# A change to a kernel

A Trainium2 kernel in raw Bass. Each change is traced through the code before it is run; then its result is given, and at the end why.

## The inputs

From the reference program:

~~~python
D_MODEL = 1024
BATCH = 1
SEQ = 512
DEPTH = 1
PLE_DIM = 256
D_MIX = D_MODEL
D_SSM = D_MIX // 2
SSM_GROUP = 16
N_SSM_GROUPS = D_SSM // SSM_GROUP
SSM_STATE = 64
D_SGU = D_MIX - D_SSM
SGU_CHUNK = 128
N_SGU_HEADS = 4
SGU_HEAD_DIM = D_SGU // N_SGU_HEADS
D_IN = D_SSM + 2 * D_SGU
PEER_HEADS = 8
PEER_NKEYS = 128
PEER_NEXPERTS = PEER_NKEYS * PEER_NKEYS
PEER_TOPK = 16
PEER_HALF = 128
PEER_QDIM = 2 * PEER_HALF
PEER_BLOCK = 128
EPS = 1e-6
_first_inputs = first_inputs
_narrow_inputs = first_inputs
DEPTH_2 = 2
N_META = 16
GRID_W = 64
BLOCK = 128
FRONT_PAD = BLOCK - N_META
D_FF = 4 * D_MODEL
A_HEADS = 4
A_DK = 128
A_DV = 128
A_CHUNK = 64
A_CONV = 5
A_QKW = A_HEADS * A_DK
A_VW = A_HEADS * A_DV
B_HEADS = 8
B_KV = 2
B_HD = 64
B_WIN = 128
B_QW = B_HEADS * B_HD
B_KVW = B_KV * B_HD
C_HEADS = 8
C_KV = 2
C_HD = 128
C_QW = C_HEADS * C_HD
C_KVW = C_KV * C_HD
ROPE_THETA = 10000.0
MIX_AB = A_VW + B_QW
IN_AB = sum(AB_SIZES)
IN_C = C_QW + 2 * C_KVW
def setup_inputs(seed=0):
    out = dict(first_inputs(seed))
    for name, value in second_inputs(seed + 1).items():
        if name != "x":
            out[name + "_2"] = value
    return out
def setup_inputs(seed=0):
    import zlib
    import numpy as np
    out = dict(_drawn_inputs(seed))
    spreads = {}
    factors = {'s5_a_re': 4.34,
     'attn_norm_g_2': 3.61,
     'a_out_norm_g_2': 7.008,
     'b_q_norm_g_2': 8.0,
     'b_k_norm_g_2': 8.0,
     'b_sink_2': 8.0,
     'c_q_norm_g_2': 8.0,
     'c_k_norm_g_2': 8.0}
    for name, (base, spread) in spreads.items():
        noise = np.random.default_rng([zlib.crc32(name.encode()), seed]).standard_normal(out[name].shape)
        drawn = base * np.exp(spread * noise) if base else spread * noise
        out[name] = __import__('jax').numpy.asarray(drawn.astype(out[name].dtype))
    for name, factor in factors.items():
        out[name] = (out[name] * factor).astype(out[name].dtype)
    return out
~~~

## The kernel

This version passes the check below. Parts that the changes do not touch are left out, as marked.

~~~python
from contextlib import ExitStack
import concourse.bass as bass
import numpy as np
from concourse import mybir
ALU = mybir.AluOpType
ACT = mybir.ActivationFunctionType
AX = mybir.AxisListType
F32 = mybir.dt.float32
F32R = mybir.dt.float32r
U32 = mybir.dt.uint32
P = 128
D = 1024
NB = 4
NH = 8
TOPK = 16
HK = NH * TOPK
EPS = 1e-6
RND = 12582912.0
TWO_PI = 6.283185
INV_2PI = 0.15915494309189535
LOW = -3.0e38
NT = 528
META = 16
CH = [(0, 106), (106, 106), (212, 106), (318, 106), (424, 104)]
HALF = [(0, 264), (264, 264)]
LEVELS = [1, 2, 4, 8, 16, 32, 64]
def level_masks():
    i = np.arange(P)[:, None]
    j = np.arange(P)[None, :]
    out = []
    for s in LEVELS:
        out.append(((i // (2 * s) == j // (2 * s)) & ((i // s) % 2 == 1) & ((j // s) % 2 == 0)).astype(np.float32))
    return out
def constants():
# ... lines 35 to 65 left out
    col = np.concatenate([np.arange(META) - META, np.tile(np.arange(64), rows)]).astype(f)
# ... lines 67 to 78 left out
def pack(parts):
    offs, at = {}, 0
    for name, a in parts.items():
        offs[name] = (at, a.shape[1])
        at += a.shape[1]
    whole = np.zeros((P, at), np.float32)
    for name, a in parts.items():
        whole[:a.shape[0], offs[name][0]:offs[name][0] + a.shape[1]] = a
    return whole, offs
class Tally:
    def __init__(self):
        self.n = {}
    def up(self, sem):
        self.n[id(sem)] = self.n.get(id(sem), 0) + 1
        return sem, 1
    def now(self, sem):
        return sem, self.n[id(sem)]
    def next(self, sem, few=1):
        self.n[id(sem)] = self.n.get(id(sem), 0) + few
        return sem, self.n[id(sem)]
RING = 6
NDG = 3
NQ = 2
NW = 4
NS = 3
NWIN = 2
NAT = 6
FRONT_STEPS = 76
TAIL_STEPS = 10
SETUP_STEPS = 7
# ... lines 109 to 111 left out
    def step(streams):
        while streams:
            name, total = streams[0]
            if taken.get(name, 0) < total:
                order.append(name)
                taken[name] = taken.get(name, 0) + 1
                return
            del streams[0]
    def heads(blk):
        return (taken.get(("front", blk), 0) - 35) // 5
# ... lines 122 to 164 left out
def build(nc, I, cst1, cst2, out, offs1, offs2):
    ctx = ExitStack()
    with ctx:
        emit(nc, ctx, I, cst1, cst2, out, offs1, offs2)
def emit(nc, ctx, I, cst1, cst2, out, offs1, offs2):
    ap = I
    def sem(name):
        return ctx.enter_context(nc.semaphore(name))
    def sbuf(stack, name, shape, dt=F32):
        return stack.enter_context(nc.sbuf_tensor(name, shape, dt))
    def twin(stack, name, shape):
        with ExitStack() as first:
            a = sbuf(first, name + "_value", shape)
        return a, sbuf(stack, name, shape)
    PS = ctx.enter_context(nc.psum_tensor("PS", [P, 8, 512], F32))
    bank = [PS[:, i, :] for i in range(8)]
    BIGr, BIG = twin(ctx, "BIG", [P, 8 * 1536])
    hT = BIG[:, 0:8 * NT].rearrange("p (k t) -> p k t", k=8)
    def early(stack, tag=""):
        e = {"C": sbuf(stack, tag + "C2", [P, cst2.shape[1]])}
        e["vec"] = sbuf(stack, tag + "vec2", [P, 104])
        e["bc"] = sbuf(stack, tag + "bc2", [P, 32])
        e["wr"] = sbuf(stack, tag + "wr", [P, 4, 8, P])
        e["w16"] = sbuf(stack, tag + "w16", [P, 8, 16])
        e["w16H"] = sbuf(stack, tag + "w16H", [P, 2, P])
        e["uHv"], e["uH"] = twin(stack, tag + "uH", [P, 8 * NT])
        return e
# ... lines 192 to 195 left out
    BT = sbuf(st, "BT", [P, 2, 4, P])
    CT = sbuf(st, "CT", [P, 2, 16, 32])
# ... lines 198 to 207 left out
    def cs(name, rows=P):
        a, w = offs1[name]
        return C1[0:rows, a:a + w]
    ident, ones = cs("ident"), cs("ones")
    X = sbuf(st, "X", [P, NB, D])
# ... lines 213 to 227 left out
    def vp(c, w):
        return vec[:, c:c + w].unsqueeze(2).to_broadcast([P, w, P])
    def f4(a):
        return a.rearrange("p (j t) -> p j t", t=P)
# ... lines 232 to 237 left out
    F = X[:, 1:3, :].rearrange("p a (j t) -> p (a j) t", t=P)
# ... lines 239 to 248 left out
    def turned(j):
        return [f4(rot[(i + 2 * j) % 4]) for i in range(4)]
    def qT(h):
        return W4[:, 2, 512 * (h % 2):512 * (h % 2) + 256]
    def q_bank(h):
        return bank[2 if h % 2 == 0 else 5]
    def bu_banks(j):
        return (bank[2], bank[3]) if j % 2 == 0 else (bank[4], bank[0])
# ... lines 257 to 268 left out
    dve = sem("dve_steps")
    var, root, rinv = sem("var"), sem("root"), sem("rinv")
# ... lines 271 to 285 left out
    E = early(st2, "held_")
# ... lines 287 to 290 left out
    R = BIG[:, 8448:8976]
    sq = [BIG[:, 8976:9504], BIG[:, 9504:10032]]
    qB = BIG[:, 10032:12144].rearrange("p (j t) -> p j t", j=4)
    vr2 = BIG[:, 12144:12272]
    GD, GW = twin(st2, "GW", [P, NS * 2048])
# ... lines 296 to 311 left out
        def __init__(self, whole):
            self.whole, self.at = whole, 0
        def __call__(self, shape):
            size = int(np.prod(shape[1:]))
            a = self.whole[:, self.at:self.at + size]
            self.at += size
            return a.rearrange("p (a b) -> p a b", b=shape[-1])
    ds = ExitStack()
    in_gd, in_uh = Place(GD), Place(E["uHv"])
    WD = []
# ... lines 322 to 350 left out
    def cs2(name, rows=P):
        a, w = offs2[name]
        return C2[0:rows, a:a + w]
    ident2, ones2 = cs2("ident"), cs2("ones")
    share = cs2("share")
    lm = [cs2("lm")[:, P * i:P * i + P] for i in range(7)]
    lmT = [cs2("lmT")[:, P * i:P * i + P] for i in range(7)]
    TOK = [(0, META)] + [(META + P * i, P) for i in range(4)]
    def r(a):
        return a.bitcast(F32R)
    class Span:
        def __init__(self, c0, w, parts, few):
            self.c0, self.w, self.parts, self.few = c0, w, parts, few
            self.cuts = range(c0, c0 + w * parts, few)
            self.halves = [(c0 + w * a, w) for a in range(parts)]
            self.order = [(0, x, a) for a in range(parts) for x in range(2)] + [(1, 0, a) for a in range(parts)]
        def out(self, i):
            return 2 * (i % 2) if self.parts == 2 else (0, 2, 1, 3)[i % 4]
        def cut(self, a):
            return a[:, self.c0:self.c0 + self.parts * self.w]
        def two(self, a):
            return self.cut(a).rearrange("p (a t) -> p a t", a=self.parts)
        def pair(self, b, rows=P):
            return PS[0:rows, b:b + self.parts, 0:self.w]
        def row_sums(self, i):
            c = i * self.few
            return PS[:, 4 + c // self.w, c % self.w:c % self.w + self.few]
    ALL, LATE = Span(0, 264, 2, 88), Span(META, 512, 1, P)
    def row(m, width):
        return cs2("sel")[:, 9 - m:9 - m + width]
    def back(m, width):
        return ident2[0:width, m:m + 1].to_broadcast([width, P])
# ... lines 383 to 389 left out
    def cols(w, c0):
        return w[:, :, c0:c0 + P]
    def mlp_weights(l):
        return [w for half in range(2) for w in
                [cols(ff1[l], P * m) for m in range(16 * half, 16 * half + 16)] +
                [ff2[l][:, 8 * q:8 * q + 8, P * m:P * m + P] for m in range(8) for q in (2 * half, 2 * half + 1)]]
    C_ORDER = (8, 9, 10, 11, 0, 1, 2, 3, 4, 5, 6, 7)
# ... lines 397 to 400 left out
    BEFORE_DELTA = 22
# ... lines 402 to 407 left out
    n_sq, n_sum, n_u, n_hi, lo_v, lo_g = (sem("n_" + x) for x in ("sq", "sum", "u", "high", "low_v", "low_g"))
    n_acc = sem("n_added")
# ... lines 410 to 437 left out
    def first_loads(e):
        e.dma_start(X[:, 0, :], xv[0]).then_inc(d_x0, 16)
        e.dma_start(C1[:, :], cst1).then_inc(d_v, 16)
        for at, src, rows in vec_rows:
            e.dma_start(vr[at:at + rows, :], src).then_inc(d_v, 16)
        e.dma_start(ldt, flat(ap["s5_log_dt"]).rearrange("(t g) -> g t", g=2),
                    allow_slow_non_contiguous=True).then_inc(d_v, 16)
# ... lines 445 to 458 left out
    def query_weight(e, i):
        if i < 16 * NB:
            m, slot = i % 16, i % NQ
            if i >= NQ:
                e.wait_ge(r_q, i - NQ + 1)
            e.dma_start(wqr[:, slot], wqv[:, :, m * P:(m + 1) * P]).then_inc(d_q[slot], 16)
# ... lines 465 to 486 left out
    def slot_free(e, i):
        j = i - RING
        if j < 0:
            return
        blk, k = j // 256, j % 256
        if k < HK:
            e.wait_ge(e_dot, HK * blk + k + 1)
        elif k % 2:
            e.wait_ge(e_pv, 64 * blk + (k - HK) // 2 + 1)
        else:
            e.wait_ge(e_ax, 64 * blk + (k - HK) // 2 + 1)
    def first_pool(e):
        for blk in range(NB):
            for k in range(2 * HK):
                i = 256 * blk + k
                if k < HK and k % TOPK == 0:
                    e.wait_ge(r_idx, NH * blk + k // TOPK + 1)
                slot_free(e, i)
                e.indirect_dma_start(
                    out=ring[:, i % RING, :], out_offset=None, in_=rows_u if k < HK else rows_v,
                    in_offset=bass.IndirectOffsetOnAxis(ap=eidx[:, blk % 2, k % HK:k % HK + 1], axis=0),
                ).then_inc(d_r[i % RING], 16)
    def row_there(i):
        return d_r[i % RING], 16 * (i // RING + 1)
    def turn(e, bk, src, n=4, at=0):
        for k in range(n):
            ins = e.transpose(bk[:, k * P:(k + 1) * P], src[:, (at + k) * P:(at + k + 1) * P], ident)
        return ins
# ... lines 515 to 539 left out
    def drive(e, n, j):
        for a, bk in enumerate(bu_banks(j)):
            for q in range(4):
                ins = e.matmul(bk[:, q * P:(q + 1) * P], BT[32 * j:32 * j + 32, a, q, :], xsT[32 * j:32 * j + 32, q, :],
                               start=True, stop=True)
        ins.then_inc(*n.up(f_bu))
    def project(e, lhs, half, first):
        for k in range(4):
            for c in range(2):
                ins = e.matmul(bank[first + c], lhs[:, k, :], w_out[:, 4 * half + k, 512 * c:512 * c + 512],
                               start=(k == 0), stop=(k == 3))
        return ins
    def front_tensor(e, n, blk):
# ... lines 553 to 555 left out
        yield
        turn(e, bank[1], xn, at=4).then_inc(*n.up(f_xTp))
        yield
        e.wait_ge(f_xT, 2 * blk + 1)
# ... lines 560 to 628 left out
        for half in range(2):
            turn(e, bank[half], hs, at=4 * half).then_inc(*n.up(r_hTp))
        yield
        for h in range(NH):
# ... lines 633 to 654 left out
    def expert_sum(e, n, blk, k):
        if k % 2:
            i = k // 2
            e.wait_ge(*row_there(256 * blk + HK + k))
            e.wait_ge(e_dg, 64 * blk + i + 1)
            for c in range(2):
                ins = e.matmul(bank[6 + c], dg[:, i % NDG, :], ring[:, (256 * blk + HK + k) % RING, 512 * c:512 * c + 512],
                               start=(k == 1), stop=(k == HK - 1))
            ins.then_inc(*n.up(e_pv))
    def meta_tensor(e, n):
        e.wait_ge(r_gate, NB)
        e.wait_ge(d_p, 48)
        for k in range(8):
            ins = e.transpose(bank[3][:, k * 16:k * 16 + 16], met[:, k * P:(k + 1) * P], ident[0:16, 0:16])
        ins.then_inc(*n.up(s_tp))
# ... lines 670 to 682 left out
    def tail_tensor(e, n, blk):
        e.wait_ge(e_x, blk + 1)
        for half in range(2):
            if blk:
                e.wait_ge(t_hT, 2 * blk - 1 + half)
            turn(e, bank[half], X[:, blk, :], at=4 * half).then_inc(*n.up(t_xTp))
            yield
        e.wait_ge(t_xT, 2 * blk + 2)
# ... lines 691 to 702 left out
        for half in range(2):
            turn(e, bank[half], W4[:, 2, :], at=4 * half).then_inc(*n.up(t_hTp))
            yield
    def first_tensor(e):
# ... lines 707 to 723 left out
    def sqrt(e, n, a):
        e.wait_ge(*n.next(var))
        e.activation(a, a, ACT.Sqrt).then_inc(*n.up(root))
    q16 = lambda i: tk[:, 16 * i:16 * i + 16]
# ... lines 728 to 812 left out
    def keep_hn(e, n, blk):
        e.wait_ge(r_hs, blk + 1)
        if blk:
            e.wait_ge(e_dot, HK * blk)
        e.copy(hn[:, :], hs).then_inc(*n.up(e_hn))
    def diagonal(e, n, blk, i):
        if i < 64:
            if i >= NDG:
                e.wait_ge(e_pv, 64 * blk + i - NDG + 1)
            e.mul(dg[:, i % NDG, :], ident, gact[:, 2 * i + 1:2 * i + 2]).then_inc(*n.up(e_dg))
    def weigh_scalar(e, n, blk):
        e.wait_ge(e_dot, HK * (blk + 1))
        e.activation(gact[:, :], act[:, :], ACT.Gelu).then_inc(*n.up(e_gelu))
        e.wait_ge(e_gact, blk + 1)
        for i in range(NDG - 1):
            diagonal(e, n, blk, i)
    def meta_scalar(e, n):
        e.wait_ge(s_tp, 10)
        e.copy(hT[:, :, 0:16], bank[3][:, 0:P].rearrange("p (k t) -> p k t", t=16)).then_inc(*n.up(t_met))
    def project_scalar(e, n, blk):
        e.wait_ge(t_pTp, blk + 1)
        e.copy(pT, bank[5][:, 0:256]).then_inc(*n.up(t_pT))
        yield
# ... lines 836 to 860 left out
    def first_scalar(e):
# ... lines 862 to 879 left out
        return n
    def inverse_root(e, n, dst, src, width):
        e.tensor_scalar(dst, src, 1.0 / width, EPS, ALU.mult, ALU.add).then_inc(*n.up(var))
        e.wait_ge(*n.next(root))
        e.reciprocal(dst, dst).then_inc(*n.up(rinv))
    def setup_vector(e, n):
        def own(ins):
            ins.then_inc(*n.up(dve))
            e.wait_ge(*n.now(dve))
# ... lines 889 to 954 left out
    def front_vector(e, n, blk):
        Xb = X[:, blk, :]
        up, now, nxt = n.up, n.now, n.next
        def mixed(first, scale):
            for c in range(2):
                ins = e.scalar_tensor_tensor(Xb[:, 512 * c:512 * c + 512], bank[first + c], scale,
                                             Xb[:, 512 * c:512 * c + 512], ALU.mult, ALU.add)
            return ins
# ... lines 963 to 982 left out
        e.wait_ge(*now(dve))
        e.tensor_scalar(lr, mv[:, :, 1], EPS, None, ALU.add).then_inc(*up(var))
        e.wait_ge(*nxt(root))
        e.reciprocal(lr, lr).then_inc(*up(rinv))
# ... lines 987 to 1013 left out
        for j in range(4):
# ... lines 1015 to 1035 left out
            for q in range(4):
                for a, src, dst in ((0, x1, x2), (1, x3, x4)):
                    ins = e.tensor_tensor_scan(dst[:, q, :], magv[:, 4 * q + j:4 * q + j + 1].to_broadcast([P, P]),
                                               src[:, q, :], carry[:, a, 4 * q + j:4 * q + j + 1], ALU.mult, ALU.add)
            ins.then_inc(*up(dve))
            yield
# ... lines 1042 to 1089 left out
        for h in range(NH):
# ... lines 1091 to 1122 left out
            e.wait_ge(*now(dve))
            e.tensor_scalar(iab[:, 0], ci, 4, None, ALU.logical_shift_right)
            e.tensor_scalar(iab[:, 1], ci, 15, None, ALU.bitwise_and).then_inc(*up(dve))
            e.wait_ge(*now(dve))
            e.tensor_copy(iabf, iab).then_inc(*up(dve))
# ... lines 1128 to 1153 left out
    def expert_dot(e, n, blk, k):
        i = 256 * blk + k
        row = ring[:, i % RING, :]
        e.wait_ge(*row_there(i))
        if k == 0:
            e.wait_ge(e_hn, blk + 1)
        e.tensor_tensor_reduce(row, row, hn[:, :], 1.0, 0.0, ALU.mult, ALU.add, act[:, k:k + 1]).then_inc(*n.up(e_dot))
    def weigh_vector(e, n, blk):
        e.wait_ge(*n.next(e_gelu))
        e.wait_ge(r_gate, blk + 1)
        e.tensor_tensor(gact[:, :], gact[:, :], gate[:, blk % 2, :], ALU.mult).then_inc(*n.up(e_gact))
        e.wait_ge(*n.now(e_gact))
    def expert_add(e, n, blk, k):
        if k % 2 == 0:
            i = 256 * blk + HK + k
            e.wait_ge(*row_there(i))
            if k:
                e.wait_ge(*n.now(e_ax))
            e.scalar_tensor_tensor(X[:, blk, :], ring[:, i % RING, :], gact[:, k:k + 1], X[:, blk, :],
                                   ALU.mult, ALU.add).then_inc(*n.up(e_ax))
    def experts_done(e, n, blk):
        e.wait_ge(e_pv, 64 * (blk + 1))
        e.wait_ge(*n.now(e_ax))
        for c in range(2):
            ins = e.tensor_tensor(X[:, blk, 512 * c:512 * c + 512], X[:, blk, 512 * c:512 * c + 512], bank[6 + c], ALU.add)
        ins.then_inc(*n.up(e_x))
    def tail_vector(e, n, blk):
        Xb = X[:, blk, :]
        up, now, nxt = n.up, n.now, n.next
# ... lines 1183 to 1238 left out
    def load_weight(e, i):
        slot, src = i % NW, weights[i]
        if i >= NW:
            e.wait_ge(w_lo, i - NW + 1)
        if pieces[i] == 2:
            for a in range(2):
                e.dma_start(wr[:, slot, :, 64 * a:64 * a + 64], src[:, :, a, :]).then_inc(d_f[slot], 16)
        else:
            e.dma_start(wr[:, slot], src).then_inc(d_f[slot], 16)
    def second_loads(e):
        e.dma_start(C2[:, :], cst2).then_inc(d_c2, 16)
        for at, src, rows, c0, c1 in vec2_rows:
            e.dma_start(vr2[at:at + rows, c0:c1], src).then_inc(d_c2, 16)
        for c0, name in ((0, "a_log_2"), (8, "dt_bias_2")):
            e.dma_start(bc[:, c0:c0 + 8], ap[name].rearrange("l d h -> (l d h)").partition_broadcast(P)).then_inc(d_c2, 16)
        e.dma_start(bc[:, 16:24], ap["b_sink_2"].rearrange("l h -> (l h)").partition_broadcast(P)).then_inc(d_c2, 16)
        e.dma_start(w16[:, :, :], win[:, :, 2048:2064]).then_inc(d_c2, 16)
        for i in range(NW):
            load_weight(e, i)
    def second_sync(e):
        for i in range(NW, len(weights)):
            load_weight(e, i)
        ov = out.rearrange("o (b p) d -> (o b) p d", p=P)
        for i in range(4):
            e.wait_ge(o_v, i + 1)
            e.wait_ge(o_a, i + 1)
            e.dma_start(ov[i], ot[:, i, :]).then_inc(d_o, 16)
        e.wait_ge(d_o, 64)
    INV_NORM0, INV_L2, INV_WIN, INV_AB, INV_MLP0, INV_C, INV_K, INV_Q, INV_MLP1 = range(29, 38)
    XP = [0, 25, 51, 77, 103]
    XV = [0, 13, 27, 41, 55]
    X_END = XV[4] + 13
    HEADS = [(t, h) for t in range(5) for h in range(8)]
    def mixer_order():
        order = []
        window = 0
        for i in range(125):
            order += [("delta", 0), ("delta", 1)]
            upto = 8 * (len(HEADS) // NWIN) * (i + 1) // 125
            for _ in range(upto - window):
                order += [("window", j) for j in range(NWIN)]
            window = upto
        return order
    def window_shape(t):
        tiles = [m for m in (t - 1, t, t + 1) if 1 <= m <= 4]
        return tiles, len(tiles) * P, TOK[tiles[0]][0]
    def delta_tensor(e, n, d):
        w_ = WD[d]
        up = n.up
        A, B, Cb = (bank[3 * d + i] for i in range(3))
        incl = cs2("tri") if d == 0 else cs2("triT")
        after = cs2("striT") if d == 0 else cs2("stri")
        for s in range(5):
# ... lines 1292 to 1294 left out
            g = bg[0:c, i, 0, 8 + 4 * d:12 + 4 * d]
            v4 = lambda a: a[0:c, :, 0:c]
            first, last = s == 0, s == 4
            if s:
# ... lines 1299 to 1368 left out
    def window_tensor(e, n, i):
        bk = bank[6 + i]
        up = n.up
        s_all, pt = wsc[:, i, :], wPT[:, i]
        for q, (t, h) in enumerate(HEADS[i::NWIN]):
# ... lines 1374 to 1388 left out
            e.wait_ge(y_act[i], 3 * q + 2)
            for m in range(len(tiles)):
                e.transpose(bk[:, m * P:m * P + qn], s[:, m * P:(m + 1) * P], ident2[0:qn, 0:qn])
            e.transpose(bk[0:META, 3 * P:3 * P + qn], s[:, WK:WK + META], ident2[0:qn, 0:qn]).then_inc(*up(y_pe[i]))
# ... lines 1393 to 1401 left out
    def second_tensor(e, n):
        up, now, nxt = n.up, n.now, n.next
        freed = {0: None, 1: None, 2: None, 3: None}
        count = {"out": 1, "unit": 0, "wide": 0}
        def gemm(operands, reader, sp=ALL):
            b = sp.out(count["out"])
            count["out"] += 1
            if freed[b]:
                e.wait_ge(*freed[b])
            freed[b] = nxt(reader)
            if sp.parts == 2:
                freed[b + 1] = freed[b]
            for q, src in enumerate(operands):
                i = count["unit"]
                count["unit"] += 1
                e.wait_ge(w_lo, i + 1)
                hi, lo = r(wH[i % NS]), r(wL[i % NS])
                for k in range(8):
                    x_hi, x_lo, ready = src[k]
                    if ready:
                        e.wait_ge(*ready)
                    first, last = q == 0 and k == 0, q == len(operands) - 1 and k == 7
                    for w_, x_, a in sp.order:
                        c0, w = sp.halves[a]
                        ins = e.matmul(bank[b + a][:, 0:w], (hi, lo)[w_][:, k * P:(k + 1) * P], (x_hi, x_lo)[x_][:, c0:c0 + w],
                                       start=(first and w_ == 0 and x_ == 0), stop=(last and w_ == 1))
                ins.then_inc(*up(g_done))
            return b
        def sums(lhs, src, first, last, sp=ALL):
            e.wait_ge(*nxt(n_sq))
            rows = lhs.shape[1]
            for a, (c0, w) in enumerate(sp.halves):
                ins = e.matmul(bank[4 + a][0:rows, 0:w], lhs, src[:, c0:c0 + w], start=first, stop=last)
            ins.then_inc(*up(n_sum))
        def wide_free():
            if count["wide"]:
                e.wait_ge(s_done, count["wide"])
            count["wide"] += 1
        def spread(lhs, rows):
            wide_free()
            for a, (c0, w) in enumerate(ALL.halves):
                ins = e.matmul(bank[6 + a][:, 0:w], lhs, rows[:, c0:c0 + w], start=True, stop=True)
            ins.then_inc(*up(s_sp))
        def normed():
            return [(r(uH[:, k, :]), r(uL[:, k, :]), nxt(lo_v if k % 2 else lo_g)) for k in range(8)]
        def waited(operands):
            return [(hi, lo, None) for hi, lo, _ in operands]
        def norm(inverted, sp=ALL):
            w = sp.few
            for src, ready, at in ((R, nxt(n_acc, 6), 300), (sq[1], nxt(n_sq, 8), 310)):
                e.wait_ge(*ready)
                for i, c0 in enumerate(sp.cuts):
                    ins = e.matmul(bank[5][0:w, at + i:at + i + 1], src[:, c0:c0 + w], share, start=True, stop=True)
            ins.then_inc(*up(n_sum))
            e.wait_ge(rinv, inverted)
            for i in range(len(sp.cuts)):
                ins = e.matmul(sp.row_sums(i), vec2[0:w, 98 + i:99 + i].to_broadcast([w, P]), ident2[0:w, 0:w], start=True, stop=True)
            ins.then_inc(*up(n_sum))
            return normed()
        def residual(operands, sp=ALL):
            for m in range(8):
                gemm(operands if m == 0 else [waited(o) for o in operands], h_res, sp)
        def mlp(last):
            sp = LATE if last else ALL
            ops = norm(INV_MLP1 if last else INV_MLP0, sp)
            for half in range(2):
                for m in range(16):
                    gemm([ops], m_val, sp)
                    ops = waited(ops)
                hops = [(r(hid[:, 0, m, :]), r(hid[:, 1, m, :]), nxt(lo_g)) for m in range(16)]
                residual([hops[0:8], hops[8:16]], sp)
        e.wait_ge(t_hT, 2 * NB)
        e.wait_ge(d_c2, 240)
        wide_free()
        e.transpose(bank[6][:, 0:97], vr2[0:97, :], ident2[0:97, 0:97]).then_inc(*up(s_vecp))
        ops = norm(INV_NORM0)
        e.wait_ge(n_w16, 2)
        for k in range(8):
            hi, lo, ready = ops[k]
            e.wait_ge(*ready)
            for a, (c0, w) in enumerate(ALL.halves):
                for z, (w_, x_) in enumerate(((0, hi), (0, lo), (1, hi))):
                    ins = e.matmul(bank[a][0:16, 0:w], r(w16H[:, w_, 16 * k:16 * k + 16]), x_[:, c0:c0 + w],
                                   start=(k == 0 and z == 0), stop=(k == 7 and z == 2))
        ins.then_inc(*up(b_tp))
        freed[0] = freed[1] = (b_copy, 1)
        ops = waited(ops)
        def l2(i):
            if i == 0:
                e.wait_ge(rinv, INV_L2)
                e.wait_ge(b_copy, 2)
            spread(back(i, 8), nrm[0:8, 0, :])
        for m in range(12):
            gemm([ops], c_raw)
            if m >= 10:
                l2(m - 10)
            if 1 <= m <= 8:
                sums(row(m - 1, 8), sq[(m - 1) % 2], m == 1, m == 8)
            if m == 1:
                e.wait_ge(b_copy, 1)
# ... lines 1502 to 1505 left out
        for m in range(6):
            gemm([ops], w_raw)
            l2(2 + m)
            if m:
                if m == 1:
                    e.wait_ge(rinv, INV_L2)
                sums(cs2("sel64")[:, 10 - 2 * m:20 - 2 * m], sq[(m - 1) % 2], m == 1, m == 5)
        e.wait_ge(w_raw, 6)
        e.wait_ge(s_done, count["wide"])
        for i, (c0, w) in enumerate(TOK):
# ... lines 1516 to 1536 left out
        for h in range(4):
            sums(row(h, 4), sq[h % 2], h == 0, h == 3)
        for i in range(NWIN):
            e.wait_ge(y_out[i], len(HEADS) // NWIN)
        e.wait_ge(rinv, INV_AB)
        for h in range(4):
# ... lines 1543 to 1547 left out
        def rope(m):
            e.wait_ge(c_x, C_ORDER.index(m) + 1)
            spread(cs2("rot"), qk[:, m, :])
        for i, m in enumerate(C_ORDER):
            gemm([ops], c_x)
            ops = waited(ops)
            if i in (1, 2):
                sums(row(i - 1, 2), sq[(m - 1) % 2], i == 1, i == 2)
                rope(m - 1)
            if i in (4, 5):
# ... lines 1558 to 1565 left out
            if 1 <= m <= 7:
                sums(row(m - 1, 8), sq[(m - 1) % 2], m == 1, False)
                rope(m - 1)
        sums(row(7, 8), sq[1], False, True)
        rope(7)
        e.wait_ge(rope_a, 1)
        wide_free()
        for i, (c0, w) in enumerate(TOK[1:]):
# ... lines 1574 to 1577 left out
        TILES = [(h, i) for h in range(8) for i in range(4)]
        for t in range(len(TILES) + 3):
            if t < len(TILES):
                h, i = TILES[t]
                q0, qn = TOK[1 + i]
# ... lines 1583 to 1588 left out
            u = t - 2
            if 0 <= u < len(TILES):
                e.wait_ge(a_p, u + 1)
                if u:
# ... lines 1593 to 1596 left out
            u = t - 3
            if 0 <= u < len(TILES):
                h = TILES[u][0]
                e.wait_ge(a_pT, u + 1)
# ... lines 1601 to 1616 left out
    def delta_scalar(e, n, d):
        w_ = WD[d]
        up = n.up
        A, B, Cb = (bank[3 * d + i] for i in range(3))
        for s in range(5):
            i = s if d == 0 else 4 - s
            c0, c = CH[i]
            pe, dv = XP[s], XV[s]
            v4 = lambda a: a[0:c, :, 0:c]
            heads = lambda bk, w, rows=P: bk[0:rows, 0:4 * w].rearrange("p (h t) -> p h t", h=4)
            gc, sfx, egc, esf = (w_["c"][0:c, k, 0:4] for k in range(4))
            e.wait_ge(x_dve[d], dv + 1)
# ... lines 1629 to 1656 left out
    def window_scalar(e, n, i):
        bk = bank[6 + i]
        up = n.up
        pt = wPT[:, i]
        for q, (t, h) in enumerate(HEADS[i::NWIN]):
# ... lines 1662 to 1664 left out
            s, nm, dn = wsc[0:qn, i, :], wsw[0:qn, i, 0:1], wsw[0:qn, i, 1:2]
            yield
            yield
            e.wait_ge(y_dve[i], 2 * q + 1)
            e.activation(s[:, 0:W1], s[:, 0:W1], ACT.Exp, bias=nm, accum_out=dn).then_inc(*up(y_act[i]))
            yield
            e.wait_ge(y_dve[i], 2 * q + 2)
            e.mul(s[:, 0:W1 - 1], s[:, 0:W1 - 1], dn).then_inc(*up(y_act[i]))
            yield
            yield
            e.wait_ge(y_pe[i], 3 * q + 2)
            e.copy(pt[:, 0:len(tiles), 0:qn], bk[:, 0:len(tiles) * P].rearrange("p (m t) -> p m t", t=P)[:, :, 0:qn])
            e.copy(pt[0:META, 3, 0:qn], bk[0:META, 3 * P:3 * P + qn]).then_inc(*up(y_act[i]))
            yield
            yield
            yield
    def second_scalar(e, n):
        up, now, nxt = n.up, n.now, n.next
        count = {"split": 0, "unit": 0, "out": 0, "sq": 0, "norm": 0}
        limit = [BEFORE_DELTA]
        def high(i):
            e.wait_ge(d_f[i % NW], loaded[i])
            if i >= NS:
                e.wait_ge(g_done, i - NS + 1)
            e.copy(r(wH[i % NS]), wr[:, i % NW].rearrange("p k n -> p (k n)")).then_inc(*up(w_hi))
        def output(units=1):
            for _ in range(units):
                count["unit"] += 1
                while count["split"] < min(count["unit"] - 1 + NS, limit[0]):
                    high(count["split"])
                    count["split"] += 1
        def out_bank(sp=ALL):
            count["out"] += 1
            return sp.out(count["out"])
        def squared(make):
            count["sq"] += 1
            if count["sq"] > 2:
                e.wait_ge(n_sum, count["sq"] - 2)
            make().then_inc(*up(n_sq))
        def square_tile(k, sp=ALL):
            if k >= 2:
                e.wait_ge(n_acc, count["norm"] + max(k - 2, 1))
            e.activation(sp.cut(sq[k % 2]), sp.cut(hT[:, k, :]), ACT.Square).then_inc(*up(n_sq))
            if k == 7:
                count["norm"] += 6
                count["sq"] += 2
        def high_half(dst, src):
            e.copy(r(dst), src).then_inc(*up(n_hi))
        def norm(sp=ALL):
            sqrt(e, n, vec2[0:sp.few, 98:98 + len(sp.cuts)])
            for k in range(8):
                e.wait_ge(*nxt(n_u))
                high_half(sp.cut(uH[:, k, :]), sp.cut(uT[:, k, :]))
        def residual(units, squares, sp=ALL):
            for m in range(8):
                output(units)
                out_bank()
                e.wait_ge(*nxt(h_res))
                if squares:
                    square_tile(m, sp)
        def mlp(last):
            sp = LATE if last else ALL
            norm(sp)
            for half in range(2):
                for m in range(16):
                    output()
                    b = out_bank(sp)
                    e.wait_ge(g_done, count["unit"])
                    e.activation(sp.two(sq[m % 2]), sp.pair(b), ACT.Relu).then_inc(*up(m_relu))
                    e.wait_ge(*nxt(m_val))
                    high_half(sp.cut(hid[:, 0, m, :]), sp.cut(value[:, m % 2, :]))
                residual(2, half and not last, sp)
        e.wait_ge(t_hT, 2 * NB)
        e.wait_ge(d_c2, 240)
        for k in range(8):
            square_tile(k)
        e.activation(bc[:, 24:32], bc[:, 0:8], ACT.Exp).then_inc(*up(v_tab))
        w16f = w16[:, :, :].rearrange("p k n -> p (k n)")
        e.copy(r(w16H[:, 0]), w16f).then_inc(*up(n_w16))
        norm()
        e.wait_ge(b_tp, 1)
        e.copy(ALL.two(ba), PS[0:16, 0:2, 0:264]).then_inc(*up(b_copy))
        for m in range(12):
            output()
            b = out_bank()
            e.wait_ge(g_done, count["unit"])
            if m >= 2:
                e.wait_ge(c_acc, m - 1)
            e.copy(ALL.two(raw[:, m % 2, 2:2 + NT]), ALL.pair(b)).then_inc(*up(c_raw))
            e.wait_ge(c_acc, m + 1)
            e.activation(conv[:, m, :], acc[:, m % 2, :], ACT.Silu).then_inc(*up(c_silu))
            if m < 8:
                e.wait_ge(*now(c_silu))
                squared(lambda: e.activation(sq[m % 2], conv[:, m, :], ACT.Square))
            if m == 1:
                e.wait_ge(b_tp, 2)
# ... lines 1761 to 1775 left out
        for m in range(6):
# ... lines 1777 to 1781 left out
            if m < 5:
                e.wait_ge(*now(w_raw))
                squared(lambda: e.activation(sq[m % 2], dst, ACT.Square))
        sqrt(e, n, nrm[0:10, 1, :])
        e.wait_ge(v_tp, 1)
# ... lines 1787 to 1800 left out
        for d in range(2):
            e.wait_ge(x_dve[d], X_END)
        limit[0] = len(weights)
        for h in range(4):
            squared(lambda: e.activation(sq[h % 2], oT[:, h, :], ACT.Square))
        for i in range(BEFORE_DELTA, BEFORE_DELTA + NS):
            high(i)
# ... lines 1808 to 1812 left out
        for i in range(NWIN):
            e.wait_ge(y_out[i], len(HEADS) // NWIN)
        for k in range(4, 8):
            high_half(uH[:, k, :], uT[:, k, :])
# ... lines 1817 to 1819 left out
        for i, m in enumerate(C_ORDER):
# ... lines 1821 to 1823 left out
            if m < 10:
                gcol = 93 if m < 8 else 94
                squared(lambda: e.activation(ALL.two(sq[m % 2]), ALL.pair(b), ACT.Square))
                e.mul(ALL.two(qk[:, m, :]), ALL.pair(b), vec2[:, gcol:gcol + 1]).then_inc(*up(c_x))
            else:
# ... lines 1829 to 1858 left out
    def delta_pool(e, n, d):
        w_ = WD[d]
        up = n.up
        lvT = lmT if d == 0 else lm
        for s in range(5):
            i = s if d == 0 else 4 - s
            c0, c = CH[i]
            pe, dv, ac = XP[s], XV[s], 11 * s
            v4 = lambda a: a[0:c, :, 0:c]
            wide = lambda v: v.unsqueeze(2).to_broadcast([c, 4, P])
            beta = bg[0:c, i, 0, 4 * d:4 * d + 4]
            esf, bge = w_["c"][0:c, 3, 0:4], w_["c"][0:c, 4, 0:4]
# ... lines 1871 to 1893 left out
    def second_pool(e):
        n = Tally()
        up, nxt = n.up, n.next
        count = {"split": 0, "unit": 0, "hi": 0}
        limit = [BEFORE_DELTA]
        def low(i):
            e.wait_ge(w_hi, i + 1)
            e.tensor_tensor(r(wL[i % NS]), wr[:, i % NW].rearrange("p k n -> p (k n)"), wH[i % NS], ALU.subtract).then_inc(*up(w_lo))
        def output(units=1):
            for _ in range(units):
                count["unit"] += 1
                while count["split"] < min(count["unit"] - 1 + NS, limit[0]):
                    low(count["split"])
                    count["split"] += 1
        def low_half(dst, value_, hi, mine=True):
            count["hi"] += 1
            if mine:
                e.wait_ge(n_hi, count["hi"])
                e.tensor_tensor(r(dst), value_, hi, ALU.subtract).then_inc(*up(lo_g))
        def norm(sp=ALL):
            for k in range(8):
                low_half(sp.cut(uL[:, k, :]), sp.cut(uT[:, k, :]), sp.cut(uH[:, k, :]), k % 2 == 0)
        def residual(units):
            for m in range(8):
                output(units)
        def mlp(last):
            sp = LATE if last else ALL
            norm(sp)
            for half in range(2):
                for m in range(16):
                    output()
                    low_half(sp.cut(hid[:, 1, m, :]), sp.cut(value[:, m % 2, :]), sp.cut(hid[:, 0, m, :]))
                residual(2)
# ... lines 1927 to 1933 left out
        for name in mixer_order():
            if name in parts:
                next(parts[name])
        limit[0] = len(weights)
        for i in range(BEFORE_DELTA, BEFORE_DELTA + NS):
            low(i)
# ... lines 1940 to 1951 left out
    def delta_vector(e, n, d):
        w_ = WD[d]
        up = n.up
# ... lines 1955 to 1957 left out
        for s in range(5):
# ... lines 1959 to 1961 left out
            first, last = s == 0, s == 4
            v4 = lambda a: a[0:c, :, 0:c]
            heads = lambda bk, w, rows=P: bk[0:rows, 0:4 * w].rearrange("p (h t) -> p h t", h=4)
            wide = lambda m: m[0:c, 0:c].unsqueeze(1).to_broadcast([c, 4, c])
            beta = bg[0:c, i, 0, 4 * d:4 * d + 4]
            gc, sfx, egc, esf, bge = (w_["c"][0:c, k, 0:4] for k in range(5))
# ... lines 1968 to 2040 left out
        up = n.up
# ... lines 2042 to 2054 left out
            e.tensor_copy(s[:, WK + META:W1], bc[0:qn, 16 + h:17 + h]).then_inc(*up(dve))
            e.wait_ge(*n.now(dve))
            e.tensor_reduce(nm, s[:, 0:W1], AX.X, ALU.max, negate=True).then_inc(*up(y_dve[i]))
            yield
            yield
            e.wait_ge(y_act[i], 3 * q + 1)
            e.reciprocal(dn, dn).then_inc(*up(y_dve[i]))
            yield
            yield
            yield
            yield
            e.wait_ge(y_pe[i], 3 * q + 3)
            e.tensor_copy(uT[64 * hh:64 * hh + 64, 4 + h // 2, q0:q0 + qn], bk[64 * hh:64 * hh + 64, 0:qn]).then_inc(*up(y_out[i]))
            yield
    def second_vector(e, n):
        up, now, nxt = n.up, n.now, n.next
        count = {"unit": 0, "out": 0, "hi": 0, "sum": 0}
        def output(units=1, sp=ALL):
            count["unit"] += units
            count["out"] += 1
            return sp.out(count["out"])
        def summed(k=1):
            count["sum"] += k
            e.wait_ge(n_sum, count["sum"])
        def inverse(dst, src, scale):
            e.tensor_scalar(dst[0], src, scale, EPS, ALU.mult, ALU.add).then_inc(*up(var))
            e.wait_ge(*nxt(root))
            e.reciprocal(dst[1], dst[1]).then_inc(*up(rinv))
            e.wait_ge(*now(rinv))
        def low_half(dst, value_, hi, mine=True):
            count["hi"] += 1
            if mine:
                e.wait_ge(n_hi, count["hi"])
                e.tensor_tensor(r(dst), value_, hi, ALU.subtract).then_inc(*up(lo_v))
        def add_square(k, sp=ALL):
            e.wait_ge(*nxt(n_sq, 2 if k == 1 else 1))
            if k == 6:
                nxt(n_sq)
            if k == 1:
                e.tensor_tensor(sp.cut(R), sp.cut(sq[0]), sp.cut(sq[1]), ALU.add).then_inc(*up(n_acc))
            else:
                e.wait_ge(*now(n_acc))
                e.tensor_tensor(sp.cut(R), sp.cut(R), sp.cut(sq[k % 2]), ALU.add).then_inc(*up(n_acc))
        def norm(gcol, sp=ALL):
            summed()
            part = lambda at: bank[5][0:sp.few, at:at + len(sp.cuts)]
            few = vec2[0:sp.few, 98:98 + len(sp.cuts)]
            e.tensor_scalar(few, part(300), EPS, None, ALU.add).then_inc(*up(dve))
            e.wait_ge(*now(dve))
            e.tensor_tensor(few, few, part(310), ALU.add).then_inc(*up(var))
            e.wait_ge(*nxt(root))
            e.reciprocal(few, few).then_inc(*up(rinv))
            e.wait_ge(*now(rinv))
            summed()
            for k in range(8):
                e.scalar_tensor_tensor(sp.two(uT[:, k, :]), sp.two(hT[:, k, :]), vec2[:, gcol + k:gcol + k + 1], sp.pair(4),
                                       ALU.mult, ALU.mult).then_inc(*up(n_u))
                low_half(sp.cut(uL[:, k, :]), sp.cut(uT[:, k, :]), sp.cut(uH[:, k, :]), k % 2 == 1)
        def residual(units, squares, sp=ALL):
            for m in range(8):
                b = output(units, sp)
                if squares and m >= 2:
                    add_square(m - 1, sp)
                e.wait_ge(g_done, count["unit"])
                e.tensor_tensor(sp.two(hT[:, m, :]), sp.two(hT[:, m, :]), sp.pair(b), ALU.add).then_inc(*up(h_res))
        def mlp(l, last):
            sp = LATE if last else ALL
            norm(16 + 8 * l, sp)
            for half in range(2):
                for m in range(16):
                    b = output(1, sp)
                    e.wait_ge(*nxt(m_relu))
                    if m >= 2:
                        e.wait_ge(lo_g, lows[0] + m - 1)
                    e.tensor_tensor(sp.two(value[:, m % 2, :]), sp.two(sq[m % 2]), sp.pair(b), ALU.mult).then_inc(*up(m_val))
                    count["hi"] += 1
                lows[0] += 16
                residual(2, half and not last, sp)
        lows = [0]
        e.wait_ge(s_vecp, 2)
        e.tensor_copy(vec2[:, 0:97], bank[6][:, 0:97]).then_inc(*up(s_done))
        e.wait_ge(*now(s_done))
        e.tensor_scalar(vec2[:, 97:98], vec2[:, 95:96], 0.125, None, ALU.mult).then_inc(*up(dve))
        e.wait_ge(*now(dve))
        for k in range(1, 7):
            add_square(k)
        norm(0)
        lows[0] += 4
        for i in range(2):
            for c0 in (0, NT + 2):
                ins = e.memset(raw[:, i, c0:c0 + 2], 0.0)
        ins.then_inc(*up(dve))
        e.wait_ge(*now(dve))
        def scaled(dst, factor):
            e.wait_ge(*nxt(s_sp))
            e.scalar_tensor_tensor(ALL.two(dst), ALL.two(dst), factor, ALL.pair(6), ALU.mult, ALU.mult).then_inc(*up(s_done))
        def l2(i):
            scaled(conv[:, i, :], 128 ** -0.5 if i < 4 else 1.0)
        for m in range(12):
            output()
            rw, ac = raw[:, m % 2, :], acc[:, m % 2, :]
            cw = lambda j: vec2[:, 32 + 12 * j + m:33 + 12 * j + m]
            e.wait_ge(*nxt(c_raw))
            if m >= 2:
                e.wait_ge(c_silu, m - 1)
            e.tensor_scalar(ac, rw[:, 0:NT], cw(0), None, ALU.mult).then_inc(*up(dve))
            for j in range(1, 5):
                e.wait_ge(*now(dve))
# ... lines 2163 to 2165 left out
            if m == 8:
                summed(8)
                inverse((ALL.two(nrm[0:8, 0, :]), nrm[0:8, 0, :]), ALL.pair(4, 8), 1.0)
        e.wait_ge(b_copy, 2)
        rate_rows = ((106, slice(0, 4)), (104, slice(4, 5)))
        line = lambda k, w, c: bc[0:w, k:k + 8].unsqueeze(1).to_broadcast([w, c.stop - c.start, 8])
        for w, c in rate_rows:
            ins = e.tensor_tensor(bg[0:w, c, 2, 0:8], bg[0:w, c, 0, 8:16], line(8, w, c), ALU.add)
        ins.then_inc(*up(dve))
        e.wait_ge(*now(dve))
        for w, c in rate_rows:
            e.tensor_scalar(bg[0:w, c, 1, 8:16], bg[0:w, c, 2, 0:8], 0.0, None, ALU.max)
            ins = e.tensor_scalar(bg[0:w, c, 1, 0:8], bg[0:w, c, 2, 0:8], -1.0, None, ALU.mult)
        ins.then_inc(*up(dve))
        e.wait_ge(*now(dve))
# ... lines 2181 to 2188 left out
        for w, c in rate_rows:
            ins = e.tensor_scalar(bg[0:w, c, 1, 8:16], bg[0:w, c, 1, 8:16], -1.0, None, ALU.mult)
        ins.then_inc(*up(dve))
        e.wait_ge(*now(dve))
# ... lines 2193 to 2196 left out
        for m in range(6):
            output()
            l2(2 + m)
        summed(5)
        inverse((ALL.two(nrm[0:10, 1, :]), nrm[0:10, 1, :]), ALL.pair(4, 10), 1.0 / 64)
        for m in range(4):
# ... lines 2203 to 2213 left out
        for name in mixer_order():
            next(parts[name])
        summed(4)
        inverse((ALL.two(R[0:4]), R[0:4]), ALL.pair(4, 4), 1.0 / P)
        for d in range(2):
# ... lines 2219 to 2229 left out
        lows[0] += 4
        nxt(n_sq, 17)
        residual(1, True)
        lows[0] += 4
# ... lines 2234 to 2236 left out
        def rope(m):
            dst, x1, x2 = qk[:, m, :], ct[:, m % 2, 0, :], ct[:, m % 2, 1, :]
            e.wait_ge(*nxt(s_sp))
            e.tensor_tensor(x1, dst, cs2("cos"), ALU.mult)
            e.tensor_tensor(ALL.two(x2), ALL.pair(6), ALL.two(cs2("sin")), ALU.mult).then_inc(*up(s_done))
            e.wait_ge(*now(s_done))
            e.tensor_tensor(dst, x1, x2, ALU.add).then_inc(*up(rope_b))
        for i, m in enumerate(C_ORDER):
# ... lines 2245 to 2247 left out
            if i == 2:
                summed(2)
                inverse((ALL.two(R[0:2]), R[0:2]), ALL.pair(4, 2), 1.0 / P)
            if i in (4, 5):
# ... lines 2252 to 2261 left out
        rope(7)
        summed(8)
        e.tensor_scalar(ALL.two(rq), ALL.pair(4, 8), 1.0, 128 * EPS, ALU.mult, ALU.add).then_inc(*up(rope_a))
        e.wait_ge(*nxt(root))
        e.reciprocal(rqc[:, :], rqc[:, :]).then_inc(*up(rinv))
        e.wait_ge(*now(rinv))
        for t in range(32 + 3):
# ... lines 2269 to 2276 left out
            if 0 <= u < 32:
# ... lines 2278 to 2280 left out
                e.wait_ge(*now(dve))
                e.tensor_scalar(s, s, dn, None, ALU.mult).then_inc(*up(a_p))
            u = t - 3
            if 0 <= u < 32:
# ... lines 2285 to 2289 left out
        lows[0] += 8
        nxt(n_sq, 10)
        residual(1, True, LATE)
        lows[0] += 4
# ... lines 2294 to 2298 left out
    def sync(e):
        first_sync(e)
        second_sync(e)
    def gpsimd(e):
        first_pool(e)
        second_pool(e)
    def scalar(e):
        second_scalar(e, first_scalar(e))
    def vector(e):
        second_vector(e, first_vector(e))
    def tensor(e):
        second_tensor(e, first_tensor(e))
# ... lines 2311 to 2315 left out
_INS = ['x', 'p', 'ln_mix_g', 'w_in', 's5_a_re', 's5_a_im', 's5_log_dt', 's5_b_re', 's5_b_im', 's5_c_re', 's5_c_im',
# ... lines 2317 to 2321 left out
def kernel(**inputs):
# ... lines 2323 to 2326 left out
    for name in _INS:
        a = np.ascontiguousarray(inputs[name])
        arrays["in_" + name] = a
        aps[name] = nc.dram_tensor("in_" + name, a.shape, mybir.dt.from_np(a.dtype), kind="ExternalInput").ap()
# ... lines 2331 to 2334 left out
    k1 = nc.dram_tensor("cst1", c1.shape, F32, kind="ExternalInput").ap()
    k2 = nc.dram_tensor("cst2", c2.shape, F32, kind="ExternalInput").ap()
    out = nc.dram_tensor("out_0", (1, 512, D), F32, kind="ExternalOutput").ap()
# ... lines 2338 to 2341 left out
~~~

## The check

Each version is built for the chip and then run in the instruction-level simulator with its race detector on. The run must end, and the outputs must be finite and agree with the reference within bounds. A version can fail by a data race, a semaphore race, a deadlock, NaN or inf, wrong values, a read of memory that it has not written, or a refusal by the build. The simulator fills memory that was never written with NaN and refuses most reads of bytes that still belong to an earlier tile.

## Change 1, to the kernel above

~~~diff
--- before.py
+++ after.py
@@ -1448,11 +1448,11 @@
             return [(hi, lo, None) for hi, lo, _ in operands]
         def norm(inverted, sp=ALL):
             w = sp.few
-            for src, ready, at in ((R, nxt(n_acc, 6), 300), (sq[1], nxt(n_sq, 8), 310)):
+            for src, ready, at in ((R, nxt(n_acc, 6), 4), (sq[1], nxt(n_sq, 8), 5)):
                 e.wait_ge(*ready)
                 for i, c0 in enumerate(sp.cuts):
-                    ins = e.matmul(bank[5][0:w, at + i:at + i + 1], src[:, c0:c0 + w], share, start=True, stop=True)
-            ins.then_inc(*up(n_sum))
+                    ins = e.matmul(bank[at][0:w, 300 + i:301 + i], src[:, c0:c0 + w], share, start=True, stop=True)
+                ins.then_inc(*up(n_sum))
             e.wait_ge(rinv, inverted)
             for i in range(len(sp.cuts)):
                 ins = e.matmul(sp.row_sums(i), vec2[0:w, 98 + i:99 + i].to_broadcast([w, P]), ident2[0:w, 0:w], start=True, stop=True)
@@ -1707,7 +1707,7 @@
             e.activation(sp.cut(sq[k % 2]), sp.cut(hT[:, k, :]), ACT.Square).then_inc(*up(n_sq))
             if k == 7:
                 count["norm"] += 6
-                count["sq"] += 2
+                count["sq"] += 3
         def high_half(dst, src):
             e.copy(r(dst), src).then_inc(*up(n_hi))
         def norm(sp=ALL):
@@ -2097,11 +2097,12 @@
                 e.tensor_tensor(sp.cut(R), sp.cut(R), sp.cut(sq[k % 2]), ALU.add).then_inc(*up(n_acc))
         def norm(gcol, sp=ALL):
             summed()
-            part = lambda at: bank[5][0:sp.few, at:at + len(sp.cuts)]
+            part = lambda at: bank[at][0:sp.few, 300:300 + len(sp.cuts)]
             few = vec2[0:sp.few, 98:98 + len(sp.cuts)]
-            e.tensor_scalar(few, part(300), EPS, None, ALU.add).then_inc(*up(dve))
+            e.tensor_scalar(few, part(4), EPS, None, ALU.add).then_inc(*up(dve))
             e.wait_ge(*now(dve))
-            e.tensor_tensor(few, few, part(310), ALU.add).then_inc(*up(var))
+            summed()
+            e.tensor_tensor(few, few, part(5), ALU.add).then_inc(*up(var))
             e.wait_ge(*nxt(root))
             e.reciprocal(few, few).then_inc(*up(rinv))
             e.wait_ge(*now(rinv))
~~~

### Trace

1. The hunks in order.
   - `second_tensor.norm`: the targets of the two tuples become banks 4 and 5, the column is 300 + i in both, and the `n_sum` increment moves inside the outer loop. Touched: PS banks 4 and 5, `R`, `sq[1]`, `n_sum`.
   - `second_scalar.square_tile`: at k == 7 `count["sq"]` grows by 3 instead of 2. Touched: the threshold of the `n_sum` waits in `squared`.
   - `second_vector.norm`: `part` reads `bank[at]` at column 300; `part(4)` feeds the first add, and a new `summed()` precedes the read of `part(5)`. Touched: banks 4 and 5, `few`, `dve`, `n_sum`.

2. Shapes and operands. For ALL, `few` is 88 and `cuts` has six entries, so each bank gets [88, 1] outputs at columns 300 to 305. For LATE, `few` is 128 with four cuts, columns 300 to 303. All lie below 512, inside one bank. The vector reads are `bank[4][0:88, 300:306]` and `bank[5][0:88, 300:306]`, the same elements. `tensor_tensor(few, few, part(5))` has one SBUF and one PSUM input, within the limit of one PSUM tensor. Every element read was written by a `start=True` matmul of the same norm.

3. `n_sum` per norm on the tensor side. The first norm used to give 1 (both sums) and 2 (row sums). It now gives 1 (R sums, bank 4), 2 (`sq[1]` sums, bank 5) and 3 (row sums). The vector side calls `summed()` before `part(4)` (wait 1), again before `part(5)` (wait 2) and again before the `n_u` loop (wait 3). These match. All increments come from one engine, whose matmuls complete in program order, so no wait is met by a different increment.

4. Do later vector counts still agree? After the first norm both sides stand at 3. Eight `sums` calls take the semaphore to 11, and `summed(8)` waits for 11. Five more reach 16, and `summed(5)` waits for 16. Four more reach 20 for `summed(4)`. The second norm uses 21, 22, 23 and the third uses 24, 25, 26. Then `summed(2)` waits for 28 and `summed(8)` for 36, and the last norm ends at 39. Each agrees with the printed `sums` calls.

5. Scalar thresholds. `squared` waits `n_sum >= count["sq"] - 2`. After the first `square_tile(7)` the count is 3.
   - m = 0: count 4, wait 2. It overwrites `sq[0]`; at 2 both R and `sq[1]` sums are finished.
   - m = 1: count 5, wait 3. It overwrites `sq[1]`, whose reader finished at 2.
   - m = 2: count 6, wait 4, the first `sums` call, which read `sq[0]`. This is exactly the value needed.
   - m = 7: count 11, wait 9, the `sums` of m = 5, on the same half `sq[1]`.

   Would an increment of 2 have been the right one? With 2, m = 2 would wait for 3 and could overwrite `sq[0]` before `sums` read it, so 3 is needed.

6. Later norms on the scalar side. Seventeen `squared` calls and seventeen `sums` calls stand between the first norm and the second, so the count is 20 on both. `residual(1, True)` brings it to 23; the end of the first mlp brings it to 26. The first `squared` of the C_ORDER loop has count 27 and waits for 25, the `sq[1]` sums of the third norm. The next waits for 26, its row sums, and the one after for 27, the first new `sums`. There are four `square_tile(7)` sites (the opening loop, the residual of AB, the residual closing mlp 0 and the LATE residual) against four norms. No value waited on needs a later act of the waiting scalar instruction: the row sums need `rinv`, whose `root` comes from the scalar `norm` that precedes the `squared` calls. No cycle arises.

7. Bank overlap within a norm. While the vector engine reads bank 4 after `n_sum` 1, the tensor engine may be writing bank 5. The Trainium skill's PSUM page states that accesses by two engines to different banks run clean; the hazard is the same bank and quadrant. The vector engine reads bank 5 only after `n_sum` 2, when the tensor engine stands at `e.wait_ge(rinv, inverted)`. That value follows the reciprocal, which follows `root` and so `var`, attached to the read of `part(5)`. The read of `part(4)` is closed earlier by `e.wait_ge(*now(dve))`. So `row_sums` finds no reader in either bank.

8. Does `row_sums` destroy a partial? For ALL it writes columns 0 to 263 of banks 4 and 5, clear of 300. For LATE it writes all 512 columns of bank 4, over 300 to 303, where the R sums now lie. Those sums were folded into `few` before `rinv`, by step 7. The overlap is harmless.

9. Bank 4 is now written before `rinv`. Could an older reader remain? The tensor engine first waits for six new `n_acc`.
   - First norm: `n_acc` comes from `add_square` in `second_vector`, which needs `n_sq` from `second_scalar`. Both engines are strict FIFO and are past their first-program reads. The tail bodies are partly left out, but their place before these calls is shown.
   - Second norm: `inverse` reads `ALL.pair(4, 4)` and ends with a wait on `rinv`, before the residual that makes `n_acc`. Delta work in bank 4 ends before that (`x_dve`, X_END).
   - Third norm: `sp.pair(4)` of the former norm is read with `n_u` on each instruction; those feed the mlp, hence the new `n_acc`.
   - Last norm: the attention lines are partly left out, so its banks are not known. The LATE residual depends on the attention output, and its squares and adds follow the attention work on both reading engines.

   No older reader is left.

10. `start=True` in bank 4 clears `has_written` bits over the whole bank. Is an accumulation open there? The groups made by `sums` in banks 4 and 5 have each had their `stop` call and been read before a norm starts. The single-matmul groups at 300 + i accumulate nothing afterwards, and `row_sums` uses `start=True` each time. No partial sum is lost.

11. Data reaching the sums. `nxt(n_acc, 6)` and `nxt(n_sq, 8)` are still evaluated once when the tuple is made, so R is complete through k = 6 and `sq[1]` holds k = 7. The mlp's Relu writes to `sq` wait on `g_done`, from gemms issued after the norm's matmuls. Values are the same sums, added in the same order.

12. Weighing. Counts on three engines move together from two to three per norm, and the new overlap is between different banks. The riskiest access is the early write to bank 4, closed by the `n_acc` wait together with the `rinv` wait before `row_sums`. Some residual doubt attaches to the left-out bodies, where an unseen `n_sum` wait would matter. The forecast is a pass.

Verdict before the run: it passes the check (chance of passing: 93 in 100).

### Result

The version passed the check. It also gave the right result on a Trainium2 chip.

## Why change 1 passed

A near version failed with a data race:

~~~text
PsumBankConflict: PSUM bank conflict (core 0): DVE READ(PS) and the earlier PE WRITE(PS) both use PSUM bank 5, partitions 0-31, and nothing orders them: the earlier instruction is PE instruction #1907 and engine DVE is only synchronized with PE instructions through #1901.
Prior Instruction I-17423 :  PE Matmult out=[dt.float32@PS_set+2875:[[4096, 88], [1, 1]]] in=[dt.float32@held_C2_set+4933:[[5190, 128], [1, 1]], dt.float32@BIG_set+9944:[[12288, 128], [1, 88]]] start_tensor_calc=True stop_tensor_calc=True tile_size=(128, 128) tile_position=(0, 0)  update:S[n_sum]++1
[cut]
~~~

From that version to this one:

~~~diff
--- before.py
+++ after.py
@@ -1449,8 +1449,8 @@
         def norm(inverted, sp=ALL):
             w = sp.few
-            for src, ready, at in ((R, nxt(n_acc, 6), 300), (sq[1], nxt(n_sq, 8), 310)):
+            for src, ready, at in ((R, nxt(n_acc, 6), 4), (sq[1], nxt(n_sq, 8), 5)):
                 e.wait_ge(*ready)
                 for i, c0 in enumerate(sp.cuts):
-                    ins = e.matmul(bank[5][0:w, at + i:at + i + 1], src[:, c0:c0 + w], share, start=True, stop=True)
+                    ins = e.matmul(bank[at][0:w, 300 + i:301 + i], src[:, c0:c0 + w], share, start=True, stop=True)
                 ins.then_inc(*up(n_sum))
             e.wait_ge(rinv, inverted)
@@ -2098,10 +2098,10 @@
         def norm(gcol, sp=ALL):
             summed()
-            part = lambda at: bank[5][0:sp.few, at:at + len(sp.cuts)]
+            part = lambda at: bank[at][0:sp.few, 300:300 + len(sp.cuts)]
             few = vec2[0:sp.few, 98:98 + len(sp.cuts)]
-            e.tensor_scalar(few, part(300), EPS, None, ALU.add).then_inc(*up(dve))
+            e.tensor_scalar(few, part(4), EPS, None, ALU.add).then_inc(*up(dve))
             e.wait_ge(*now(dve))
             summed()
-            e.tensor_tensor(few, few, part(310), ALU.add).then_inc(*up(var))
+            e.tensor_tensor(few, few, part(5), ALU.add).then_inc(*up(var))
             e.wait_ge(*nxt(root))
             e.reciprocal(few, few).then_inc(*up(rinv))
~~~

The easiest place to break is the new overlap. `ins.then_inc(*up(n_sum))` now fires after the `R` sums, so the vector engine reads a partial while the tensor engine still writes the `sq[1]` sums.

`bank[at]` with 4 and 5 keeps this right, because the first read is `part(4)` while the open writes go to bank 5. `part(5)` follows a second `summed()`, and the row sums wait on `rinv`.

The near version kept both results in bank 5, at columns 300 and 310. Its message shows a PE write at PS+2875: 2875 − 5·512 = 315 = 310 + 5, with source BIG+9944 = 9504 + 5·88. That is the sixth `sq[1]` matmul. The vector engine was synchronized only through #1901, likely the last `R` sum, six before #1907. The reader is likely `part(300)`, since the message does not name it.

Disjoint columns do not help. The message's rule is bank and partitions, and the Trainium skill's PSUM page agrees: two engines in one bank and quadrant collide, while different banks run clean. The near version's behaviour on a chip is not run.

The counts close as well: three `n_sum` steps per norm, three `summed()` calls, and `count["sq"] += 3`.

The trace in hindsight. The forecast was right. Step 7 decided it: it set bank 4 reads against bank 5 writes, which is exactly what the near version lacked.

One claim is false: step 5 says that with a step of 2 the scalar engine could overwrite `sq[0]` at m = 2 before `sums` read it. The recount gives `n_sum` 3, 11, 16, 20, 23, 26, 28, 36, 39 on both sides, and the scalar counts 3, 20, 23, 26 agree. At m = 2 the wait is 4, where a step of 2 would give 3, but `sq[0]` would still be safe there: `e.wait_ge(g_done, count["unit"])` waits for the third gemm, which the tensor engine issues after the `sums` on `sq[0]`. The step of 3 is needed in the loop over h, which has no such wait: at h = 2 a step of 2 would wait for 16, and the `sums` that reads `sq[0]` is increment 17.

Step 9 rested on left-out attention and tail lines for older readers of bank 4, and step 4 on unprinted lines holding no further `n_sum` use. The pass settles these doubts for the checker; the chip's right result is separate support.

To carry over. When a semaphore increment is split so that a reader starts on part of a result, check that the writes still open go to another PSUM bank or quadrant than the one read, since disjoint columns do not suffice. Recount every later threshold of that semaphore on each engine.
